# Bidirectional gated linear attention and pooling block with modulated, gated output

A Trainium2 kernel in Tile, and a series of changes to it. Each change is traced through the code, then its result is given.

The kernel normalises and modulates 256 context and 1024 latent tokens, runs four heads of bidirectional gated linear attention, a four-group window-pooling branch and two sigmoid gates, then merges the branches and projects the result with `w_out`. Most fp32 operands of the projections are split into a float32r high part and a low part, so that TensorE accumulates three products per tile in PSUM; several later projections use a seven-product block scheme in `block_product`, whose weight sums are built on VectorE. ScalarE applies activations and evacuates PSUM, VectorE does elementwise work and scans, GpSimd does powers and memsets, and the sync queue moves data, with intermediate results parked in DRAM tiles. Each SBUF tile made by `T` belongs to a tag with a fixed number of slots in `BUFS`, and the PSUM banks are shared by tag in `BANKS`. Tile derives all semaphores from the accesses and gives a slot on only after the earlier tile's last access.

## The kernel

This version passes the check below.

~~~python
from contextlib import ExitStack
import numpy as np
import concourse.bass as bass
import concourse.tile as tile
from concourse import mybir
from concourse._compat import with_exitstack
F32 = mybir.dt.float32
F32R = mybir.dt.float32r
U8 = mybir.dt.uint8
AF = mybir.ActivationFunctionType
ALU = mybir.AluOpType
P = 128
D = 1024
KT = D // P
L = 1024
LC = 256
NH = 4
HALF = 512
CPH = HALF // P
INV_NORM = 1.0 / 16.0
EPS = 1e-6
LEVELS = (64, 32, 16, 8, 4, 2, 1)
WINDOWS = (2, 4, 8, 16)
PAD = 8
O_Q, O_K, O_V, O_ZA, O_LR, O_UB, O_ZB, O_GA, O_GB = 0, 512, 1024, 2048, 3072, 3104, 4128, 5152, 6176
R_C, R_CC, R_BSH, R_BSC, R_NG, R_PS, R_BF, R_BB, R_GG, N_ROWS = 0, 8, 16, 24, 32, 40, 48, 52, 56, 58
C_ID, C_ONE, C_M, C_CNT, N_CONST = 0, 128, 256, 258, 284
BUFS = dict(h=32, wr=2, wh=4, wl=4, z=2, t8=1, lr=4, s2=8, sw=2, v=8, qk=8, bx=2, A=2, kt=2, S=6, S0=4, on=1,
            tb=4, dec=4, r2=4)
BANKS = dict(pj=3, sc=2, o=1, st=1, tr=1)
@with_exitstack
def hybrid_kernel(ctx: ExitStack, tc: tile.TileContext, x, ctx_in, rows, w_mod, b_gate_row,
                  w_in, w_up_f, w_up_b, w_pool, w_a, w_b, w_out, fin_g, consts, masks, rope, out):
    nc = tc.nc
    sb = ctx.enter_context(tc.tile_pool(name="sb", bufs=1))
    ps = ctx.enter_context(tc.tile_pool(name="ps", bufs=1, space=bass.MemoryType.PSUM))
    dr = ctx.enter_context(tc.tile_pool(name="dr", bufs=1, space=bass.MemoryType.DRAM))
    n_tiles = [0]
    def T(tag, shape, dt=F32):
        n_tiles[0] += 1
        return sb.tile(shape, dt, name=f"{tag}_{n_tiles[0]}", tag=tag, bufs=BUFS[tag])
    def PT(tag):
        n_tiles[0] += 1
        return ps.tile([P, HALF], F32, name=f"p{tag}_{n_tiles[0]}", tag=tag, bufs=BANKS[tag])
    def const(name, shape, dt=F32):
        return sb.tile(shape, dt, name=name)
    def act(out, in_, func=AF.Copy, **kw):
        return nc.scalar.activation(out, in_, func, **kw)
    def tt(out, a, b, op):
        return nc.vector.tensor_tensor(out=out, in0=a, in1=b, op=op)
    def ts(out, a, s1, op0, s2=None, op1=None):
        if op1 is None:
            return nc.vector.tensor_scalar(out=out, in0=a, scalar1=s1, scalar2=None, op0=op0)
        return nc.vector.tensor_scalar(out=out, in0=a, scalar1=s1, scalar2=s2, op0=op0, op1=op1)
    def stt(out, a, s, b, op0, op1):
        return nc.vector.scalar_tensor_tensor(out=out, in0=a, scalar=s, in1=b, op0=op0, op1=op1)
    def mm(out, lhsT, rhs, start, stop):
        return nc.tensor.matmul(out, lhsT=lhsT, rhs=rhs, start=start, stop=stop)
    def load(out, in_):
        return nc.sync.dma_start(out=out, in_=in_)
    def split(hi, lo, src):
        act(hi, src)
        tt(lo, src, hi.bitcast(F32), ALU.subtract)
    def chunks(ap, n=P):
        return ap.rearrange("p (c n) -> p c n", n=n)
    cst = const("cst", [P, N_CONST])
    load(cst, consts)
    ident = cst[:, C_ID:C_ID + P]
    ones = cst[:, C_ONE:C_ONE + P]
    m_lo = cst[:, C_M:C_M + 1]
    m_sgn = cst[:, C_M + 1:C_M + 2]
    rows_sb = T("on", [N_ROWS, P])
    load(rows_sb, rows)
    cols = const("cols", [P, N_ROWS])
    pcol = PT("tr")
    nc.tensor.transpose(pcol[:, :N_ROWS], rows_sb, ident[:N_ROWS, :N_ROWS])
    silc = const("silc", [P, KT, 2])
    act(silc.rearrange("p k s -> p s k"), chunks(pcol[:, R_C:R_C + 16], KT), AF.Silu)
    act(cols, pcol[:, :N_ROWS])
    b1 = const("b1", [P, KT])
    ts(b1, cols[:, R_BSC:R_BSC + KT], 1.0, ALU.add)
    mhalf = const("mhalf", [P, 1])
    nc.vector.memset(mhalf, -0.5)
    msk = const("msk", [P, len(LEVELS), P], U8)
    pow_in = const("pow_in", [P, 10])
    rstd0 = const("rstd0", [P, 10])
    ssq = const("ssq", [P, 10, 2])
    junk = T("A", [P, HALF])
    xs = [None] * 10
    def load_x(t, tags):
        src = ctx_in[t * P:(t + 1) * P] if t < 2 else x[(t - 2) * P:(t - 1) * P]
        xs[t] = [T(tags[dh], [P, HALF]) for dh in range(2)]
        for dh in range(2):
            load(xs[t][dh], src[:, dh * HALF:(dh + 1) * HALF])
    def normalise(t):
        for dh in range(2):
            act(junk, xs[t][dh], AF.Square, accum_out=ssq[:, t, dh:dh + 1])
        tt(pow_in[:, t:t + 1], ssq[:, t, 0:1], ssq[:, t, 1:2], ALU.add)
        ts(pow_in[:, t:t + 1], pow_in[:, t:t + 1], 1.0 / D, ALU.mult, EPS, ALU.add)
        nc.gpsimd.tensor_tensor(out=rstd0[:, t:t + 1], in0=pow_in[:, t:t + 1], in1=mhalf, op=ALU.pow)
        for dh in range(2):
            ts(xs[t][dh], xs[t][dh], rstd0[:, t:t + 1], ALU.mult)
    def load_half(g):
        for t in range(4):
            load_x(2 + g * 4 + t, [("v", "qk")[g]] * 2)
        for t in range(4):
            normalise(2 + g * 4 + t)
    def low_rank_weights():
        wraw = T("wr", [P, KT, 32])
        load(wraw, w_in[:, O_LR:O_LR + 32].rearrange("(k p) n -> p k n", p=P))
        wlh, wll = T("wh", [P, KT, 32], F32R), T("wl", [P, KT, 32], F32R)
        split(wlh, wll, wraw)
        wlr = T("z", [P, KT, 2, 2, 2, 16], F32R)
        for d in range(2):
            for part, srcw in enumerate((wlh, wll)):
                for rep in range(2):
                    act(wlr[:, :, d, part, rep, :], srcw[:, :, d * 16:(d + 1) * 16].bitcast(F32))
        wup = T("wr", [P, HALF])
        for rep in range(4):
            load(wup[rep * 16:(rep + 1) * 16], w_up_f)
            load(wup[64 + rep * 16:64 + (rep + 1) * 16], w_up_b)
        wup_hi, wup_lo = T("lr", [P, HALF], F32R), T("lr", [P, HALF], F32R)
        split(wup_hi, wup_lo, wup)
        return wlr, wup_hi, wup_lo
    sA = const("sA", [P, KT, 2])
    shA = const("shA", [P, KT, 2])
    pmt = PT("o")
    sil4 = const("sil4", [P, KT, 4])
    nc.gpsimd.memset(sil4, 0.0)
    act(sil4[:, :, 0:2], silc)
    cs4 = const("cs4", [P, KT, 4], F32R)
    split(cs4[:, :, 0:2], cs4[:, :, 2:4], silc)
    for b in range(4):
        s_, half_ = b % 2, b // 2
        c0 = s_ * D + half_ * HALF
        pm = PT("st" if b % 2 else "tr")
        if b == 2:
            wlr, wup_hi, wup_lo = low_rank_weights()
            for t in range(2):
                load_x(t, ["S0", "S0"])
            for t in range(2):
                normalise(t)
        for kt in range(KT):
            w = T("h", [P, HALF])
            load(w, w_mod[kt * P:(kt + 1) * P, c0:c0 + HALF])
            if kt % 2 == 0:
                mm(pm[:4], sil4[:, kt, :], w, kt == 0, kt == KT - 1)
                continue
            hi, lo = T("wh", [P, HALF], F32R), T("wl", [P, HALF], F32R)
            split(hi, lo, w)
            mm(pm[:4], cs4[:, kt, :], hi, kt == 0, False)
            mm(pm[:4], cs4[:, kt, :], lo, False, kt == KT - 1)
        mrow = T("on", [4, HALF])
        act(mrow, pm[:4])
        for i in range(4):
            nc.tensor.transpose(pmt[:, b * 16 + i * 4:b * 16 + i * 4 + 4], mrow[:, i * P:(i + 1) * P], ident[:4, :4])
        mv = chunks(pmt[:, b * 16:b * 16 + 16], 4)
        ks = slice(half_ * 4, half_ * 4 + 4)
        col4 = lambda ap: chunks(ap, 1).to_broadcast([P, 4, 2])
        if s_ == 0:
            tt(shA[:, ks, :], mv[:, :, 2:4], col4(cols[:, R_BSH + half_ * 4:R_BSH + half_ * 4 + 4]), ALU.add)
            tt(shA[:, ks, :], shA[:, ks, :], mv[:, :, 0:2], ALU.add)
        else:
            tt(sA[:, ks, :], mv[:, :, 2:4], col4(b1[:, ks]), ALU.add)
            tt(sA[:, ks, :], sA[:, ks, :], mv[:, :, 0:2], ALU.add)
            tt(sA[:, ks, :], sA[:, ks, :], col4(cols[:, R_NG + half_ * 4:R_NG + half_ * 4 + 4]), ALU.mult)
    def modulate(kt, t0, n, c, ptag):
        pt = PT(ptag)
        for i in range(n // P):
            nc.tensor.transpose(pt[:, i * P:(i + 1) * P],
                                xs[t0 + i][kt // 4][:, (kt % 4) * P:(kt % 4 + 1) * P], ident)
        return pt[:, :n], sA[:, kt, c:c + 1], shA[:, kt, c:c + 1]
    hc = [None] * KT
    for kt in range(KT):
        if kt % 2 == 0:
            hc2 = T("s2", [P, 2, LC])
        hc[kt] = hc2[:, kt % 2, :]
        pt, sc_c, sh_c = modulate(kt, 0, LC, 1, "pj" if kt % 2 else "sc")
        act(hc[kt], pt, AF.Identity, scale=sc_c, bias=sh_c)
    hH = [[None] * KT for _ in range(2)]
    hL = [[None] * KT for _ in range(2)]
    def latent_half(g):
        for kt in range(KT):
            hH[g][kt], hL[g][kt] = T("h", [P, HALF], F32R), T("h", [P, HALF], F32R)
            pt, sc_c, sh_c = modulate(kt, 2 + g * 4, HALF, 0, "sc")
            hf = T("kt", [P, HALF])
            if kt % 2:
                act(hf, pt, AF.Identity, scale=sc_c, bias=sh_c)
                act(hH[g][kt], hf)
            else:
                act(hH[g][kt], pt, AF.Identity, scale=sc_c, bias=sh_c)
                ts(hf, pt, sc_c, ALU.mult, sh_c, ALU.add)
            tt(hL[g][kt], hf, hH[g][kt].bitcast(F32), ALU.subtract)
    def wslot(src, shape, col_scale=None):
        _, nk, n = shape
        per = HALF // n
        parts = []
        with tc.high_priority():
            raw = T("wr", shape)
            load(raw, src)
            if col_scale is not None:
                tt(raw, raw, col_scale.rearrange("p (k n) -> p k n", k=1).to_broadcast(shape), ALU.mult)
            for k0 in range(0, nk, per):
                kn = min(per, nk - k0)
                hi, lo = T("wh", [P, kn, n], F32R), T("wl", [P, kn, n], F32R)
                split(hi, lo, raw[:, k0:k0 + kn, :])
                parts += [(hi[:, i, :], lo[:, i, :]) for i in range(kn)]
        return parts
    def wcols(w, c0, n=P):
        return w[:, c0:c0 + n].rearrange("(k p) n -> p k n", p=P)
    def wquad(w, c0, col_scale=None):
        parts = []
        for kh in range(2):
            src = w[kh * HALF:(kh + 1) * HALF, c0:c0 + 256]
            parts += wslot(src.rearrange("(k p) n -> p k n", p=P), [P, 4, 256], col_scale)
        return parts
    def proj_t(w, rhs_hi, rhs_lo, n):
        pt = PT("pj")
        nk = len(w)
        for k in range(nk):
            whi, wlo = w[k]
            mm(pt[:, :n], whi, rhs_hi[k], k == 0, False)
            mm(pt[:, :n], whi, rhs_lo[k], False, False)
            mm(pt[:, :n], wlo, rhs_hi[k], False, k == nk - 1)
        return pt
    def proj_n(w, lhs_hi, lhs_lo, tok):
        pt = PT("pj")
        for k in range(KT):
            whi, wlo = w[k]
            mm(pt[:, :256], lhs_hi[k][:, tok], whi, k == 0, False)
            mm(pt[:, :256], lhs_hi[k][:, tok], wlo, False, False)
            mm(pt[:, :256], lhs_lo[k][:, tok], whi, False, k == KT - 1)
        return pt
    R = [None] * 3
    def low_rank(seg, rh, rl):
        n = LC if seg == 0 else HALF
        pt = PT("pj")
        for k in range(KT):
            wl_k = wlr[:, k].rearrange("p d a r n -> p (d a r n)")
            if seg == 0:
                mm(pt[:, :n], wl_k.bitcast(F32), rh[k], k == 0, k == KT - 1)
            else:
                mm(pt[:, :n], wl_k, rh[k], k == 0, False)
                mm(pt[:, :n], wl_k, rl[k], False, k == KT - 1)
        hi_t, t_t = T("sw", [P, HALF], F32R), T("sw", [P, HALF])
        act(hi_t[:, :n], pt[:, :n])
        act(t_t[:, :n], pt[:, :n], scale=m_lo)
        R[seg] = T("lr", [P, HALF], F32R)
        stt(R[seg][:, :n], hi_t[:, :n].bitcast(F32), m_sgn, t_t[:, :n], ALU.mult, ALU.add)
    def gate_in(pt, h, d, seg, n):
        rr = R[seg][64 * d:64 * d + 64, :n]
        for i, w in enumerate((wup_hi, wup_lo)):
            mm(pt, w[64 * d:64 * d + 64, h * P:(h + 1) * P], rr, i == 0, i == 1)
        return cols[:, R_BF + 4 * d + h:R_BF + 4 * d + h + 1]
    def scan(out, src, init):
        nc.vector.tensor_tensor_scan(out=out, data0=ones[:, :out.shape[-1]], data1=src, initial=init,
                                     op0=ALU.mult, op1=ALU.add)
    S0 = [None] * NH
    def ctx_gates():
        e = T("t8", [P, NH, 2, LC])
        xm = [T("bx", [P, 2, 2, LC]) for _ in range(2)]
        for h in range(NH):
            pt = PT("o")
            for d in range(2):
                pd = pt[:, d * LC:(d + 1) * LC]
                bcol = gate_in(pd, h, d, 0, LC)
                act(e[:, h, d, :], pd, AF.Abs, bias=bcol)
                ts(xm[h // 2][:, h % 2, d, :], pd, bcol, ALU.add, 0.0, ALU.min)
        act(e, e, AF.Exp, scale=-1.0)
        act(e, e, AF.Ln, bias=1.0)
        for h in range(NH):
            ls = xm[h // 2][:, h % 2]
            tt(ls, ls, e[:, h], ALU.subtract)
            for c in range(2):
                c0, c1 = c * P, (c + 1) * P
                scan(e[:, h, 0, c0:c1], ls[:, 0, c0:c1], e[:, h, 0, c0 - 1:c0] if c else 0.0)
            scan(e[:, h, 1, 1:P], ls[:, 1, 0:P - 1], 0.0)
            scan(e[:, h, 1, P:LC], ls[:, 1, P - 1:LC - 1], e[:, h, 1, P - 1:P])
        nc.gpsimd.memset(e[:, :, 1, 0:1], 0.0)
        return e
    def transpose_k(src, tag):
        pt = PT("tr")
        for i in range(CPH):
            nc.tensor.transpose(pt[:, i * P:(i + 1) * P], src[:, i * P:(i + 1) * P], ident)
        kT = T(tag, [P, CPH, P])
        act(kT, chunks(pt))
        return kT
    def ctx_weights(src, shape):
        n_ctx[0] += 1
        w = T("z" if n_ctx[0] % 3 == 2 else "wr", shape)
        load(w, src)
        return w
    n_ctx = [0]
    def ctx_proj(h):
        wk = ctx_weights(wcols(w_in, O_K + h * P), [P, KT, P])
        pc = PT("pj")
        for k in range(KT):
            mm(pc[:, :LC], wk[:, k, :], hc[k], k == 0, k == KT - 1)
        kc = T("s2", [P, LC])
        act(kc, pc[:, :LC])
        vc = T("S", [P, 2, 256])
        pv = chunks(PT("pj"), 256)
        wv = []
        for kh in range(2):
            src = w_in[kh * HALF:(kh + 1) * HALF, O_V + h * 256:O_V + (h + 1) * 256]
            wv.append(ctx_weights(src.rearrange("(k p) n -> p k n", p=P), [P, 4, 256]))
        for t in range(2):
            for k in range(KT):
                mm(pv[:, t, :], hc[k][:, t * P:(t + 1) * P], wv[k // 4][:, k % 4, :], k == 0, k == KT - 1)
        act(vc, pv)
        return kc, vc
    def ctx_state(h, kc, vc):
        bc, xc = e_ctx[:, h, 0, :], e_ctx[:, h, 1, :]
        kk = T("bx", [P, 2, LC])
        tt(kk[:, 0, :], bc[:, LC - 1:LC].to_broadcast([P, LC]), bc, ALU.subtract)
        act(kk[:, 0, :], kk[:, 0, :], AF.Exp, scale=INV_NORM)
        act(kk[:, 1, :], xc, AF.Exp, scale=INV_NORM)
        tt(kk, kk, kc.rearrange("p (d n) -> p d n", d=1).to_broadcast([P, 2, LC]), ALU.mult)
        kT = transpose_k(kk.rearrange("p d n -> p (d n)"), "on")
        pt = PT("st")
        for d in range(2):
            for c in range(2):
                mm(pt[:, d * 256:(d + 1) * 256], kT[:, d * 2 + c, :], vc[:, c, :], c == 0, c == 1)
        S0[h] = T("S0", [P, 2, 256])
        act(S0[h], chunks(pt, 256))
    def rope_apply(pt, hf, scale):
        q = T("qk", [P, HALF])
        act(q, pt, scale=scale)
        sw = T("sw", [P, HALF])
        for a in range(2):
            for b in range(2):
                o = a * 64 + b * 32
                i = a * 64 + (1 - b) * 32
                load(sw[o:o + 32], q[i:i + 32])
        sl = slice(hf * HALF, (hf + 1) * HALF)
        tt(q, q, cosT[:, sl], ALU.mult)
        tt(sw, sw, sinT[:, sl], ALU.mult)
        tt(q, q, sw, ALU.add)
        return q
    def head_proj(h):
        st = {"q": [None, None], "k": [None, None], "v": []}
        wv = wquad(w_in, O_V + h * 256)
        for t in range(8):
            if t % 2 == 0:
                vt = T("v", [P, 2, 256])
            pt = proj_n(wv, hH[t // CPH], hL[t // CPH], slice((t % CPH) * P, (t % CPH + 1) * P))
            act(vt[:, t % 2, :], pt[:, :256])
            st["v"].append(vt[:, t % 2, :])
        wk = wslot(wcols(w_in, O_K + h * P), [P, KT, P])
        for hf in range(2):
            st["k"][hf] = rope_apply(proj_t(wk, hH[hf], hL[hf], HALF), hf, 1.0)
        wq = wslot(wcols(w_in, O_Q + h * P), [P, KT, P])
        for hf in range(2):
            st["q"][hf] = rope_apply(proj_t(wq, hH[hf], hL[hf], HALF), hf, float(P) ** -0.5)
        return st
    def gates(h):
        e, xm, tb = [None, None], [None, None], [None, None]
        for hf in (1, 0):
            e[hf] = T("bx", [P, 2, HALF])
            xm[hf] = [T("s2", [P, HALF]) for _ in range(2)]
            for d in range(2):
                pt = PT("pj")
                bcol = gate_in(pt, h, d, hf + 1, HALF)
                act(e[hf][:, d, :], pt, AF.Abs, bias=bcol)
                ts(xm[hf][d], pt, bcol, ALU.add, 0.0, ALU.min)
        for hf in (1, 0):
            act(e[hf], e[hf], AF.Exp, scale=-1.0)
        for hf in (1, 0):
            act(e[hf], e[hf], AF.Ln, bias=1.0)
        for hf in (1, 0):
            for d in range(2):
                tt(xm[hf][d], xm[hf][d], e[hf][:, d, :], ALU.subtract)
            bt, xt = e[hf][:, 0, :], e[hf][:, 1, :]
            for c in range(CPH):
                c0, c1 = c * P, (c + 1) * P
                scan(xt[:, c0 + 1:c1], xm[hf][1][:, c0:c1 - 1], 0.0)
                scan(bt[:, c0:c1], xm[hf][0][:, c0:c1], 0.0)
            nc.gpsimd.memset(chunks(xt)[:, :, 0:1], 0.0)
            tb[hf] = T("tb", [P, CPH])
            tt(tb[hf], chunks(xt)[:, :, P - 1], chunks(xm[hf][1])[:, :, P - 1], ALU.add)
        return [t[:, 0, :] for t in e], [t[:, 1, :] for t in e], tb
    def scaled_exp(dst, src, k):
        act(dst, src, AF.Exp, scale=INV_NORM)
        tt(dst, dst, k, ALU.mult)
    def level_scores(hl, li, A, q, k, B, X):
        nb = HALF // (2 * hl)
        Bv, Xv = chunks(B, 2 * hl), chunks(X, 2 * hl)
        bm = Bv[:, :, hl - 1:hl].to_broadcast([P, nb, hl])
        xm = Xv[:, :, hl:hl + 1].to_broadcast([P, nb, hl])
        eq = T("s2", [P, HALF])
        eqv = chunks(eq, 2 * hl)
        tt(eqv[:, :, hl:], Bv[:, :, hl:], bm, ALU.subtract)
        tt(eqv[:, :, :hl], xm, Xv[:, :, :hl], ALU.subtract)
        scaled_exp(eq, eq, q)
        ek = k
        if hl > 1:
            ek = T("s2", [P, HALF])
            ekv = chunks(ek, 2 * hl)
            tt(ekv[:, :, :hl], bm, Bv[:, :, :hl], ALU.subtract)
            tt(ekv[:, :, hl:], Xv[:, :, hl:], xm, ALU.subtract)
            scaled_exp(ek, ek, k)
        pl = PT("sc")
        for c in range(CPH):
            cs = slice(c * P, (c + 1) * P)
            mm(pl[:, cs], ek[:, cs], eq[:, cs], True, True)
        nc.vector.copy_predicated(A, msk[:, li:li + 1, :].to_broadcast([P, CPH, P]), chunks(pl))
    def gla(h, st):
        q, k, v = st["q"], st["k"], st["v"]
        B, X, TB = gates(h)
        wz = [wslot(wcols(w_in, O_ZA + h * 256 + m * P), [P, KT, P]) for m in range(2)]
        ga = [T("z", [P, L + 2 * PAD]) for _ in range(2)]
        for m in range(2):
            for hf in range(2):
                act(ga[m][:, hf * HALF:(hf + 1) * HALF], proj_t(wz[m], hH[hf], hL[hf], HALF))
            act(ga[m][:, :L], ga[m][:, :L], AF.Silu)
        ST = [T("S", [P, 2, 256]) for _ in range(6)]
        slots = [t[:, i, :] for t in ST for i in range(2)]
        Sb = slots[:7] + [S0[h][:, 1, :]]
        Sf = [S0[h][:, 0, :]] + slots[7:11] + slots[:3]
        dec = [None, None]
        for hf in (1, 0):
            dec[hf] = T("dec", [P, 2, CPH])
            act(dec[hf][:, 0, :], chunks(B[hf])[:, :, P - 1], AF.Exp, scale=INV_NORM)
            act(dec[hf][:, 1, :], TB[hf], AF.Exp, scale=INV_NORM)
        for hf in (1, 0):
            kb = T("s2", [P, HALF])
            scaled_exp(kb, X[hf], k[hf])
            kT = transpose_k(kb, "kt")
            for c in range(CPH - 1, -1, -1):
                ch = hf * CPH + c
                if ch == 0:
                    continue
                if c % 2 == 1:
                    pt = chunks(PT("st"), 256)
                mm(pt[:, c % 2, :], kT[:, c, :], v[ch], True, True)
                stt(Sb[ch - 1], Sb[ch], dec[hf][:, 1, c:c + 1], pt[:, c % 2, :], ALU.mult, ALU.add)
        for hf in range(2):
            A = T("A", [P, CPH, P])
            pd = PT("sc")
            for c in range(CPH):
                cs = slice(c * P, (c + 1) * P)
                mm(pd[:, cs], k[hf][:, cs], q[hf][:, cs], True, True)
            stt(A, chunks(pd), 2.0, ident.rearrange("p (c n) -> p c n", c=1).to_broadcast([P, CPH, P]),
                ALU.mult, ALU.mult)
            for li, hl in enumerate(LEVELS):
                level_scores(hl, li, A, q[hf], k[hf], B[hf], X[hf])
            qf = T("s2", [P, HALF])
            scaled_exp(qf, B[hf], q[hf])
            qb = T("s2", [P, HALF])
            tt(chunks(qb), chunks(TB[hf], 1).to_broadcast([P, CPH, P]), chunks(X[hf]), ALU.subtract)
            scaled_exp(qb, qb, q[hf])
            kf = T("s2", [P, HALF])
            tt(chunks(kf), chunks(B[hf])[:, :, P - 1:P].to_broadcast([P, CPH, P]), chunks(B[hf]), ALU.subtract)
            scaled_exp(kf, kf, k[hf])
            kT = transpose_k(kf, "kt")
            for c in range(CPH):
                ch = hf * CPH + c
                if ch == 7:
                    continue
                if c % 2 == 0:
                    pt = chunks(PT("st"), 256)
                mm(pt[:, c % 2, :], kT[:, c, :], v[ch], True, True)
                stt(Sf[ch + 1], Sf[ch], dec[hf][:, 0, c:c + 1], pt[:, c % 2, :], ALU.mult, ALU.add)
            for cp in range(2):
                po = chunks(PT("o"), 256)
                on = T("on", [P, 2, 256])
                r2 = T("r2", [P, 3, 2])
                for j in range(2):
                    c = cp * 2 + j
                    ch = hf * CPH + c
                    cs = slice(c * P, (c + 1) * P)
                    mm(po[:, j, :], A[:, c, :], v[ch], True, False)
                    mm(po[:, j, :], qf[:, cs], Sf[ch], False, False)
                    mm(po[:, j, :], qb[:, cs], Sb[ch], False, True)
                    act(on[:, j, :], po[:, j, :], AF.Square, accum_out=r2[:, 0, j:j + 1])
                ts(r2[:, 1, :], r2[:, 0, :], 1.0 / 256, ALU.mult, EPS, ALU.add)
                nc.gpsimd.tensor_tensor(out=r2[:, 2, :], in0=r2[:, 1, :], in1=mhalf.to_broadcast([P, 2]), op=ALU.pow)
                for j in range(2):
                    act(on[:, j, :], po[:, j, :], scale=r2[:, 2, j:j + 1])
                ptr = PT("tr")
                for m in range(2):
                    for j in range(2):
                        nc.tensor.transpose(ptr[:, m * 256 + j * P:m * 256 + (j + 1) * P],
                                            on[:, j, m * P:(m + 1) * P], ident)
                for m in range(2):
                    ch = hf * CPH + cp * 2
                    gs = ga[m][:, ch * P:(ch + 2) * P]
                    stt(gs, ptr[:, m * 256:(m + 1) * 256], cols[:, R_GG + m:R_GG + m + 1], gs,
                        ALU.mult, ALU.mult)
        for m in range(2):
            load(ga_dram[2 * h + m], ga[m][:, :L])
    low_rank(0, hc, None)
    kv = [ctx_proj(0)]
    load_half(0)
    e_ctx = ctx_gates()
    latent_half(0)
    load_half(1)
    kv.append(ctx_proj(1))
    low_rank(1, hH[0], hL[0])
    latent_half(1)
    ctx_state(0, *kv[0])
    ctx_state(1, *kv[1])
    kv.append(ctx_proj(2))
    low_rank(2, hH[1], hL[1])
    kv.append(ctx_proj(3))
    ctx_state(2, *kv[2])
    ctx_state(3, *kv[3])
    msk_f = T("t8", [P, len(LEVELS), P])
    load(msk_f, masks)
    nc.vector.tensor_copy(msk, msk_f)
    rope_t = T("t8", [P, 2, L])
    load(rope_t, rope)
    cosT, sinT = rope_t[:, 0, :], rope_t[:, 1, :]
    ga_dram = [dr.tile([P, L], F32, name=f"ga{i}") for i in range(2 * NH)]
    st = head_proj(0)
    for h in range(NH):
        gla(h, st)
        if h + 1 < NH:
            st = head_proj(h + 1)
    def pool_gate(g):
        zb = [[None, None], [None, None]]
        for m in range(2):
            wz = wslot(wcols(w_in, O_ZB + g * 256 + m * P), [P, KT, P])
            for hf in range(2):
                zb[m][hf] = T("qk", [P, HALF])
                act(zb[m][hf], proj_t(wz, hH[hf], hL[hf], HALF), AF.Silu)
        return zb
    OPS = ("R11", "T2", "T3", "T1", "R21", "T4", "R22")
    gb_dram = [{n: dr.tile([P, HALF], F32, name=f"gb{g}_{n}") for n in OPS} for g in range(4)]
    cnt0 = [C_CNT + sum(WINDOWS[:g]) - g for g in range(4)]
    def pool_pad():
        u = T("t8", [P, 2, L + 2 * PAD])
        nc.gpsimd.memset(u[:, :, :PAD], 0.0)
        nc.gpsimd.memset(u[:, :, PAD + L:], 0.0)
        return u
    def pool_u(g):
        u = pool_pad()
        for m in range(2):
            wu = wslot(wcols(w_in, O_UB + g * 256 + m * P), [P, KT, P])
            for hf in range(2):
                act(u[:, m, PAD + hf * HALF:PAD + (hf + 1) * HALF], proj_t(wu, hH[hf], hL[hf], HALF))
        return u
    def pool_diff(g, u):
        w = WINDOWS[g]
        half = w // 2
        s = [T("z", [P, L + 2 * PAD]) for _ in range(2)]
        a, b = 1, PAD + L + 7
        tt(s[0][:, a:b], u[:, a - 1:b - 1], u[:, a:b], ALU.add)
        cur, step = 0, 1
        while step * 2 < w:
            a, b = a + step, b - step
            tt(s[1 - cur][:, a:b], s[cur][:, a - step:b - step], s[cur][:, a + step:b + step], ALU.add)
            cur, step = 1 - cur, step * 2
        sv = s[cur][:, PAD:PAD + L]
        for c0, n, t0 in ((cnt0[g], half, 0), (cnt0[g] + half, half - 1, L - half + 1)):
            if n:
                tt(sv[:, t0:t0 + n], sv[:, t0:t0 + n], cst[:, c0:c0 + n], ALU.mult)
        stt(sv, sv, 1.0 / w, u[:, PAD:PAD + L], ALU.mult, ALU.subtract)
        res = []
        for hf in range(2):
            res.append((T("s2", [P, HALF], F32R), T("s2", [P, HALF], F32R)))
            split(*res[hf], sv[:, hf * HALF:(hf + 1) * HALF])
        return res
    def block_values(g, r11, r12, r22, r21):
        dst = gb_dram[g]
        load(dst["R11"], r11)
        load(dst["R22"], r22)
        load(dst["R21"], r21)
        tt(r11, r12, r11, ALU.subtract)
        load(dst["T1"], r11)
        tt(r12, r22, r12, ALU.subtract)
        load(dst["T3"], r12)
        tt(r22, r22, r11, ALU.subtract)
        load(dst["T2"], r22)
        tt(r21, r21, r22, ALU.subtract)
        load(dst["T4"], r21)
    def pool_mix(g, d, zb):
        wp = wslot(w_pool[g].rearrange("(k p) n -> p k n", p=P), [P, 2, 256])
        for m in range(2):
            kt = 2 * g + m
            wpm = [tuple(t[:, m * P:(m + 1) * P] for t in pair) for pair in wp]
            for hf in range(2):
                pt = proj_t(wpm, [d[i][hf][0] for i in range(2)], [d[i][hf][1] for i in range(2)], HALF)
                z_ = zb[m][hf]
                stt(z_, pt, cols[:, R_PS + kt:R_PS + kt + 1], z_, ALU.mult, ALU.mult)
        block_values(g, zb[0][0], zb[0][1], zb[1][1], zb[1][0])
    t8_row = [None]
    def slot2(tag, dt=F32R):
        if tag == "bx":
            big = T("bx", [P, 2, HALF], dt)
            return big[:, 0, :], big[:, 1, :]
        if tag == "t8":
            if t8_row[0] is None:
                t8_row[0] = T("t8", [P, 2, L + 2 * PAD], dt)
                row = t8_row[0][:, 0, :]
            else:
                row, t8_row[0] = t8_row[0][:, 1, :], None
            return row[:, :HALF], row[:, HALF:L]
        if tag == "z":
            big = T("z", [P, L + 2 * PAD], dt)
            return big[:, :HALF], big[:, HALF:L]
        return T(tag, [P, HALF], dt), T(tag, [P, HALF], dt)
    def half(ap, hf):
        return ap[:, hf * HALF:(hf + 1) * HALF]
    def f(t):
        return t.bitcast(F32)
    def block_operands(o, val):
        def put(n, v):
            if n not in o:
                o[n] = slot2(tags[n])
                split(*o[n], v)
        r11, r12, r22, r21, tags = val
        put("R11", r11)
        tt(r11, r12, r11, ALU.subtract)
        tt(r12, r22, r12, ALU.subtract)
        put("R22", r22)
        tt(r22, r22, r11, ALU.subtract)
        put("R21", r21)
        tt(r21, r21, r22, ALU.subtract)
        for n, v in (("T2", r22), ("T3", r12), ("T1", r11), ("T4", r21)):
            put(n, v)
        return o
    def operands_h(g, tags, temps):
        k0, k1 = 2 * g, 2 * g + 1
        o = {"R11": (hH[0][k0], hL[0][k0]), "R21": (hH[0][k1], hL[0][k1]), "R22": (hH[1][k1], hL[1][k1])}
        val = [T(t, [P, HALF]) for t in temps]
        for v, (hf, kt) in zip(val, ((0, k0), (1, k0), (1, k1), (0, k1))):
            tt(v, f(hH[hf][kt]), f(hL[hf][kt]), ALU.add)
        return block_operands(o, val + [tags])
    def operands_dram(src, tags):
        o = {}
        for n in OPS:
            raw = T("qk", [P, HALF])
            load(raw, src[n])
            o[n] = slot2(tags[n])
            split(*o[n], raw)
        return o
    n_pieces = [0]
    piece_tag = ["h"]
    def block_weights(w, c0):
        raw = [T("wr", [P, 4, 256]) for _ in range(2)]
        for j in range(2):
            load(raw[j], w[:, c0:c0 + 256].rearrange("(g j p) n -> j p g n", j=2, p=P)[j])
        (l11, l21), (l12, l22) = [(r[:, :, :P], r[:, :, P:]) for r in raw]
        def piece():
            n_pieces[0] += 1
            th, tl = (("wh", "wl"), ("wh", "wl"), (piece_tag[0],) * 2)[n_pieces[0] % 3]
            return T(th, [P, 4, P], F32R), T(tl, [P, 4, P], F32R)
        res = {}
        def put(n, v):
            res[n] = piece()
            split(*res[n], v)
        put("L11", l11)
        s1 = T("on", [P, 4, P])
        tt(s1, l21, l22, ALU.add)
        tt(l21, l11, l21, ALU.subtract)
        tt(l11, s1, l11, ALU.subtract)
        put("S2", l11)
        put("S3", l21)
        put("S1", s1)
        put("L12", l12)
        tt(l12, l12, l11, ALU.subtract)
        put("L22", l22)
        put("S4", l12)
        return res
    PRODUCTS = (("L11", "R11"), ("S2", "T2"), ("S3", "T3"), ("S1", "T1"), ("L12", "R21"), ("L22", "T4"), ("S4", "R22"))
    BANK_CYCLE = ("pj", "sc", "pj", "sc", "pj")
    n_banks = [0]
    def block_product(w, c0, ops, outs, post, by_rows=False, pre=None):
        with tc.high_priority():
            wt = block_weights(w, c0)
        if pre:
            pre()
        (o11, o12), (o21, o22) = outs
        def part(pt, i, g):
            (a_hi, a_lo), (x_hi, x_lo) = wt[PRODUCTS[i][0]], ops[g][PRODUCTS[i][1]]
            mm(pt, a_hi[:, g, :], x_hi, g == 0, False)
            mm(pt, a_hi[:, g, :], x_lo, False, False)
            mm(pt, a_lo[:, g, :], x_hi, False, g == 3)
        def take(pt, i):
            if i == 0:
                act(o11, pt)
            elif i == 1:
                tt(o12, o11, pt, ALU.add)
            elif i == 2:
                tt(o21, o12, pt, ALU.add)
            elif i == 3:
                tt(o22, o21, pt, ALU.add)
                tt(o12, o12, pt, ALU.add)
                post(1, 1)
            elif i == 4:
                tt(o11, o11, pt, ALU.add)
                post(0, 0)
            elif i == 5:
                tt(o21, o21, pt, ALU.add)
                post(1, 0)
            else:
                tt(o12, o12, pt, ALU.add)
                post(0, 1)
        if by_rows:
            banks = [PT(t) for t in ("pj", "pj", "pj", "sc", "sc", "o", "st")]
            for g in range(4):
                for i in range(7):
                    part(banks[i], i, g)
            for i in range(7):
                take(banks[i], i)
            return
        for i in range(7):
            n_banks[0] += 1
            pt = PT(BANK_CYCLE[n_banks[0] % 5])
            for g in range(4):
                part(pt, i, g)
            take(pt, i)
    h_tags = {"T2": ["v"] * 4, "T3": ["lr", "lr", "S0", "S0"], "T1": ["S", "S", "S", "A"], "T4": ["bx", "bx", "kt", "sw"]}
    h_ops = []
    order = (3, 2, 1, 0)
    def pool_gate_blocks(g, by_rows=False):
        outs = [[T("qk", [P, HALF]) for _ in range(2)] for _ in range(2)]
        block_product(w_in, O_ZB + g * 256, h_ops, outs,
                      lambda m, hf: act(outs[m][hf], outs[m][hf], AF.Silu), by_rows)
        return outs
    def pool_u_blocks(g, by_rows=False):
        u = pool_pad()
        outs = [[u[:, m, PAD + hf * HALF:PAD + (hf + 1) * HALF] for hf in range(2)] for m in range(2)]
        block_product(w_in, O_UB + g * 256, h_ops, outs, lambda m, hf: None, by_rows)
        return u
    def add_h_ops():
        k = len(h_ops)
        h_ops.append(operands_h(k, {n: t[k] for n, t in h_tags.items()},
                                ("A", "A", "sw", "sw") if k < 3 else ("wh", "wh", "wl", "wl")))
    def out_tiles(tag="s2"):
        return [[T(tag, [P, HALF]) for _ in range(2)] for _ in range(2)]
    sg_dram = [[dr.tile([P, L], F32, name=f"sg{i}_{m}") for m in range(KT)] for i in range(2)]
    def gate_pair(i, mp, tag="s2"):
        outs = out_tiles(tag)
        def post(m, hf):
            act(outs[m][hf], outs[m][hf], AF.Sigmoid)
            load(half(sg_dram[i][2 * mp + m], hf), outs[m][hf])
        block_product(w_in, (O_GB, O_GA)[i] + mp * 256, h_ops, outs, post)
    zb, u = pool_gate(order[0]), pool_u(order[0])
    for i, g in enumerate(order):
        d = [pool_diff(g, u[:, m, :]) for m in range(2)]
        if i == 0:
            zb_next = pool_gate(order[1])
            u = pool_u(order[1])
        elif i < 3:
            zb_next, u = pool_gate_blocks(order[i + 1]), pool_u_blocks(order[i + 1])
        else:
            gate_pair(0, 0, "h")
        pool_mix(g, d, zb)
        if i == 0:
            for k in range(4):
                add_h_ops()
        zb = zb_next
    piece_tag[0] = "qk"
    def release_order(tags):
        return [tags[n][g] for n in OPS for g in range(4)]
    def op_tags(lists):
        return {n: [lists[g][i] for g in range(4)] for i, n in enumerate(OPS)}
    freed = release_order(dict(h_tags, R11=["h"] * 4, R21=["h"] * 4, R22=["h"] * 4))
    b_tags = op_tags([["h"] * 4 + ["t8"] * 2 + ["z"], freed[:7], freed[7:14], freed[14:21]])
    spare = freed[21:]
    mb_dram = [dr.tile([P, L], F32, name=f"mb{m}") for m in range(KT)]
    gate = T("z", [P, L + 2 * PAD])[:, :D]
    nc.gpsimd.memset(gate, 0.0)
    load(gate[0:1, :], b_gate_row)
    def gb_operands(g):
        return operands_dram(gb_dram[g], {n: b_tags[n][g] for n in OPS})
    gb_ops = []
    for i in range(2):
        for mp in range(4):
            if (i, mp) != (0, 0):
                gate_pair(i, mp)
            if (i, mp) == (1, 1):
                gb_ops.append(gb_operands(0))
    gb_ops += [gb_operands(g) for g in range(1, 4)]
    def pool_out(mp):
        outs, sg = out_tiles(), {}
        def pre():
            for m, hf in ((1, 1), (0, 0), (1, 0), (0, 1)):
                sg[m, hf] = T("qk", [P, HALF])
                load(sg[m, hf], half(sg_dram[0][2 * mp + m], hf))
        def post(m, hf):
            tt(outs[m][hf], outs[m][hf], sg[m, hf], ALU.mult)
            load(half(mb_dram[2 * mp + m], hf), outs[m][hf])
        block_product(w_b, mp * 256, gb_ops, outs, post, mp == 0, pre)
    for mp in range(4):
        pool_out(mp)
    freed = release_order(b_tags)
    ga_tags, rest = spare + freed[:9], freed[9:]
    mb_tags, rest = rest[:2], rest[2:]
    gaH = [[None] * KT for _ in range(2)]
    gaL = [[None] * KT for _ in range(2)]
    for kt in range(KT):
        for hf in range(2):
            pair = slot2(ga_tags[2 * kt + hf])
            raw = T("qk", [P, HALF])
            load(raw, half(ga_dram[kt], hf))
            split(*pair, raw)
            gaH[hf][kt], gaL[hf][kt] = pair
    merged = []
    for m in range(KT):
        o = [T("s2", [P, HALF]) for _ in range(2)] if m < 4 else slot2(rest.pop(0), F32)
        wy = wslot(wcols(w_a, m * P), [P, KT, P])
        mb = slot2(mb_tags[m % 2], F32)
        for hf in range(2):
            sg = T("qk", [P, HALF])
            load(sg, half(sg_dram[1][m], hf))
            load(mb[hf], half(mb_dram[m], hf))
            tt(o[hf], sg, proj_t(wy, gaH[hf], gaL[hf], HALF), ALU.mult)
            tt(o[hf], o[hf], mb[hf], ALU.add)
        merged.append(o)
        if m < 4:
            for kt in (2 * m, 2 * m + 1):
                for hf in range(2):
                    wgt = T("qk", [P, HALF])
                    load(wgt, half(w_mod[kt * P:(kt + 1) * P, 2 * D:], hf))
                    stt(half(gate, hf), wgt, silc[:, kt, 0:1], half(gate, hf), ALU.mult, ALU.add)
        elif m == 4:
            for hf in range(2):
                pt = PT("tr")
                mm(pt, ones, half(gate, hf), True, True)
                act(half(gate, hf), pt)
    mH = [[None] * KT for _ in range(2)]
    mL = [[None] * KT for _ in range(2)]
    for m in range(KT):
        for hf in range(2):
            mH[hf][m], mL[hf][m] = slot2(ga_tags[2 * m + hf])
            split(mH[hf][m], mL[hf][m], merged[m][hf])
    rest += mb_tags
    y = [slot2(rest.pop(0), F32) for t in range(KT)]
    for t in range(KT):
        for dh in range(2):
            load(y[t][dh], x[t * P:(t + 1) * P, dh * HALF:(dh + 1) * HALF])
    fg = T("z", [P, L + 2 * PAD])[:, :D]
    load(fg, fin_g.partition_broadcast(P))
    yss = const("yss", [P, KT, 4])
    yst = const("yst", [P, KT, 3])
    def finish(t):
        ts(yst[:, t, 1:2], yss[:, t, 3:4], 1.0 / D, ALU.mult, yst[:, t, 0:1], ALU.add)
        nc.gpsimd.tensor_tensor(out=yst[:, t, 2:3], in0=yst[:, t, 1:2], in1=mhalf, op=ALU.pow)
        for dh in range(2):
            act(y[t][dh], y[t][dh], scale=yst[:, t, 2:3])
            load(out[t * P:(t + 1) * P, dh * HALF:(dh + 1) * HALF], y[t][dh])
    for c in range(4):
        cs = slice(c * 256, (c + 1) * 256)
        wo = wquad(w_out, c * 256, gate[:, cs])
        for t in range(KT):
            hf = t // CPH
            pt = proj_n(wo, mH[hf], mL[hf], slice((t % CPH) * P, (t % CPH + 1) * P))
            yv = y[t][c // 2][:, (c % 2) * 256:(c % 2 + 1) * 256]
            tt(yv, yv, pt[:, :256], ALU.add)
            sq = T("s2", [P, 256])
            act(sq, yv, AF.Square, accum_out=yss[:, t, c:c + 1])
            tt(yv, yv, fg[:, cs], ALU.mult)
            if c == 2:
                nc.vector.tensor_reduce(out=yst[:, t, 0:1], in_=yss[:, t, :3], op=ALU.add, axis=mybir.AxisListType.X)
                ts(yst[:, t, 0:1], yst[:, t, 0:1], 1.0 / D, ALU.mult, EPS, ALU.add)
            if c == 3:
                finish(t)
def shape_constants():
    cst = np.zeros((P, N_CONST), np.float32)
    cst[:, C_ID:C_ID + P] = np.eye(P)
    cst[:, C_ONE:C_ONE + P] = 1.0
    lo_row = (np.arange(P) // 16) % 2
    cst[:, C_M] = lo_row
    cst[:, C_M + 1] = 1 - 2 * lo_row
    c0 = C_CNT
    for w in WINDOWS:
        h = w // 2
        cst[:, c0:c0 + h] = w / (np.arange(h) + h)
        t = np.arange(L - h + 1, L)
        cst[:, c0 + h:c0 + w - 1] = w / (L - t + h)
        c0 += w - 1
    i = np.arange(P)
    masks = np.zeros((P, len(LEVELS), P), np.float32)
    for n, h in enumerate(LEVELS):
        same = (i[:, None] // (2 * h)) == (i[None, :] // (2 * h))
        other = (i[:, None] // h) != (i[None, :] // h)
        masks[:, n, :] = same & other
    nf = 32
    freqs = (np.float32(10000.0) ** (-np.arange(nf, dtype=np.float32) / nf)).astype(np.float32)
    t = np.arange(L)
    row, col = (t // 64).astype(np.float32), (t % 64).astype(np.float32)
    rope = np.zeros((P, 2, L), np.float32)
    for a, pos in enumerate((row, col)):
        ang = (pos[None, :] * freqs[:, None]).astype(np.float32)
        for b in range(2):
            sl = slice(a * 64 + b * 32, a * 64 + b * 32 + 32)
            rope[sl, 0] = np.cos(ang)
            rope[sl, 1] = np.sin(ang) * (1 if b else -1)
    return cst, masks, rope
def kernel(**inputs):
    import concourse.bacc as bacc
    from concourse.bass_utils import run_bass_kernel_spmd
    def get(name):
        return np.ascontiguousarray(inputs[name])
    b_mod = get("b_mod")[0]
    rows = np.concatenate([
        get("c").reshape(8, P), get("c_ctx").reshape(8, P), b_mod[:2 * D].reshape(16, P),
        get("norm_g").reshape(8, P), get("pool_scale").reshape(8, P), get("b_gate_f").reshape(4, P),
        get("b_gate_b").reshape(4, P), get("gla_norm_g").reshape(2, P)], axis=0)
    cst, masks, rope = shape_constants()
    arrays = {
        "x": get("x")[0], "ctx": get("ctx")[0], "rows": rows, "w_mod": get("w_mod")[0],
        "b_gate_row": np.ascontiguousarray(b_mod[2 * D:]).reshape(1, D), "w_in": get("w_in")[0],
        "w_up_f": get("w_gate_up_f")[0], "w_up_b": get("w_gate_up_b")[0], "w_pool": get("w_pool")[0],
        "w_a": get("w_branch_a")[0], "w_b": get("w_branch_b")[0], "w_out": get("w_out")[0],
        "fin_g": get("final_norm_g"), "consts": cst, "masks": masks, "rope": rope,
    }
    nc = bacc.Bacc("TRN2", target_bir_lowering=False, num_devices=1)
    args = [nc.dram_tensor(n, a.shape, mybir.dt.from_np(a.dtype), kind="ExternalInput").ap()
            for n, a in arrays.items()]
    args.append(nc.dram_tensor("out", (L, D), F32, kind="ExternalOutput").ap())
    with tile.TileContext(nc) as tc:
        hybrid_kernel(tc, *args)
    r = run_bass_kernel_spmd(nc, [arrays], core_ids=[0])
    return r.results[0]["out"].reshape(1, L, D)
~~~

## The check

Each version is built for the chip and then run in the instruction-level simulator with its race detector on. The run must end, and the outputs must be finite and agree with the reference within bounds. A version can fail by a data race (a PSUM bank conflict among them), a semaphore race, a deadlock, NaN or inf, wrong values, a read of memory that it has not written, or a refusal by the build. The simulator fills memory that was never written with NaN and refuses most reads of bytes that still belong to an earlier tile. Tile gives a tile its slot at its first write; tiles of one tag take their slots in the order in which the code first writes them, while other ready work may be reordered; a deadlock over slots is found when the kernel is built.

## Change 1, to the kernel above

~~~diff
--- before.py
+++ after.py
@@ -1,4 +1,4 @@
-from contextlib import ExitStack
+from contextlib import ExitStack, nullcontext
 import numpy as np
 import concourse.bass as bass
 import concourse.tile as tile
@@ -25,7 +25,7 @@
 O_Q, O_K, O_V, O_ZA, O_LR, O_UB, O_ZB, O_GA, O_GB = 0, 512, 1024, 2048, 3072, 3104, 4128, 5152, 6176
 R_C, R_CC, R_BSH, R_BSC, R_NG, R_PS, R_BF, R_BB, R_GG, N_ROWS = 0, 8, 16, 24, 32, 40, 48, 52, 56, 58
 C_ID, C_ONE, C_M, C_CNT, N_CONST = 0, 128, 256, 258, 284
-BUFS = dict(h=32, wr=2, wh=4, wl=4, z=2, t8=1, lr=4, s2=8, sw=2, v=8, qk=8, bx=2, A=2, kt=2, S=6, S0=4, on=1,
+BUFS = dict(h=32, wr=2, wh=4, wl=4, z=2, t8=1, lr=5, s2=8, sw=2, v=8, qk=8, bx=2, A=2, kt=2, S=6, S0=4, on=1,
             tb=4, dec=4, r2=4)
 BANKS = dict(pj=3, sc=2, o=1, st=1, tr=1)
 @with_exitstack
~~~

The change gives the `lr` tag five slots instead of four in `BUFS` and imports `nullcontext` beside `ExitStack`. Two things are to be checked: whether all SBUF tiles and constants still fit in a partition with the added `lr` slot, and whether the `lr` tiles holding `wup_hi`, `wup_lo`, `R` and the later `T3` operands each get a slot only after its earlier tile's last read.

With `lr=5`, the tags whose largest tile is 2,048 B hold 86 slots, 176,128 B per partition. `wr` and `bx` add 16,384 B, `z` two slots of 4,160 B, `t8` 8,320 B, and `tb`, `dec` and `r2` 384 B. The constants, each rounded up to 32 B, add 3,264 B. The sum is 212,800 B. The Trainium skill's SBUF page leaves 224 − 16, about 208 KiB, so everything fits, though barely.

The first five `lr` tiles are `wup_hi`, `wup_lo` and `R[0]` to `R[2]`, now one slot each. `R[0]` is last read in `ctx_gates`, the other four by the `gate_in` matmuls of `gates(3)`. The next four are the `T3` pairs of groups 0 and 1, written by `add_h_ops` after `gla(3, st)`. A slot passes on only after its tile's accessors, and no `gate_in` matmul reads a `T3` operand, so no release waits on a later `lr` tile. The slots change hands after the last reads.

Verdict: it passes the check.

Result: the version passed the check.

## Change 2, to the kernel above

~~~diff
--- before.py
+++ after.py
@@ -764,26 +764,39 @@
     gate = T("z", [P, L + 2 * PAD])[:, :D]
     nc.gpsimd.memset(gate, 0.0)
     load(gate[0:1, :], b_gate_row)
+    def gate_pair(i, mp):
+        outs = out_tiles()
+        def post(m, hf):
+            act(outs[m][hf], outs[m][hf], AF.Sigmoid)
+            load(half(sg_dram[i][2 * mp + m], hf), outs[m][hf])
+        block_product(w_in, (O_GB, O_GA)[i] + mp * 256, h_ops, outs, post)
     def gb_operands(g):
         return operands_dram(gb_dram[g], {n: b_tags[n][g] for n in OPS})
     gb_ops = []
     for i in range(2):
         for mp in range(4):
-            if (i, mp) != (0, 0):
-                gate_pair(i, mp)
+            gate_pair(i, mp)
             if (i, mp) == (1, 1):
                 gb_ops.append(gb_operands(0))
+            if (i, mp) == (1, 1):
+                gb_ops.append(gb_operands(0))
+            for hf in range(2):
+                kt = i * 4 + mp
+                wgt = T("qk", [P, HALF])
+                load(wgt, half(w_mod[kt * P:(kt + 1) * P, 2 * D:], hf))
+                stt(half(gate, hf), wgt, silc[:, kt, 0:1], half(gate, hf), ALU.mult, ALU.add)
     gb_ops += [gb_operands(g) for g in range(1, 4)]
+    def sig_tiles(i, mp):
+        sg = [[T("qk", [P, HALF]) for _ in range(2)] for _ in range(2)]
+        for m, hf in ((1, 1), (0, 0), (1, 0), (0, 1)):
+            load(sg[m][hf], half(sg_dram[i][2 * mp + m], hf))
+        return sg
     def pool_out(mp):
-        outs, sg = out_tiles(), {}
-        def pre():
-            for m, hf in ((1, 1), (0, 0), (1, 0), (0, 1)):
-                sg[m, hf] = T("qk", [P, HALF])
-                load(sg[m, hf], half(sg_dram[0][2 * mp + m], hf))
+        outs, sg = out_tiles(), sig_tiles(0, mp)
         def post(m, hf):
-            tt(outs[m][hf], outs[m][hf], sg[m, hf], ALU.mult)
+            tt(outs[m][hf], outs[m][hf], sg[m][hf], ALU.mult)
             load(half(mb_dram[2 * mp + m], hf), outs[m][hf])
-        block_product(w_b, mp * 256, gb_ops, outs, post, mp == 0, pre)
+        block_product(w_b, mp * 256, gb_ops, outs, post, by_rows=mp == 0)
     for mp in range(4):
         pool_out(mp)
     freed = release_order(b_tags)
~~~

The change redefines `gate_pair` locally, calls it for all eight pairs, adds a second `gb_operands(0)` append and `w_mod` accumulation to that loop, and loads sigmoid tiles before `block_product` through `sig_tiles`. Two things are to be checked: whether `gb_ops` holds one operand set per group, in order, with obtainable slots, and whether each `w_mod` term enters `gate` exactly once.

At `(1, 1)` the loop appends `gb_operands(0)` twice, so `gb_ops` has five entries and `gb_ops[1]` is group 0 again. `b_tags` gives group 0 four `h` pairs, one `t8` tile and one `z` tile. The first set takes 8 `h` slots, and `h_ops` keeps the other 24 until `gate_pair(1, 3)`. It also takes the single `t8` slot and, beside `gate`, the second `z` slot.

The second set's seven `raw` tiles therefore cannot be split and hold 7 of 8 `qk` slots. In `gate_pair(1, 2)`, `S3` is piece 80, and 80 % 3 = 2 puts it in `qk`: its high part takes the eighth slot, its low part gets none. Both `wr` tiles stay held, `gate_pair(1, 3)` cannot load weights, `h_ops` never ends, and no `h` slot frees for the second set. The circle is closed.

`gate` receives every `w_mod` term in this loop and again under `if m < 4:`. That doubling would show only in values; the deadlock is found earlier, at build.

Verdict: it deadlocks.

Result: the version deadlocked.

~~~text
DeadlockException: Deadlock detected!
Tile wr_1476_7868 (needed by I-7870, InstDMACopy from kernel.py::60) is waiting for a slot of tag 'wr' of pool 'sb' (bufs=2); all of that tag's slots are held by wr_1446_7714, wr_1447_7715.
Tile h_1424_7668 (needed by I-7670, InstActivation from kernel.py::48) is waiting for a slot of tag 'h' of pool 'sb' (bufs=32); all of that tag's slots are held by h_126_548, h_127_549, h_130_559, h_131_560, h_134_570, h_135_571, h_138_581, h_139_582, h_1407_7630, h_1408_7631, h_1410_7636, h_1411_7637, h_1413_7642, h_1414_7643, h_1416_7648, h_1417_7649, h_142_592, h_143_593, h_146_603, h_147_604, h_150_614, h_151_615, h_154_625, h_155_626, h_181_750, h_182_751, h_189_772, h_190_773, h_197_794, h_198_795, h_205_816, h_206_817.
[cut]
~~~

## Change 3, to the kernel above

~~~diff
--- before.py
+++ after.py
@@ -666,11 +666,9 @@
     PRODUCTS = (("L11", "R11"), ("S2", "T2"), ("S3", "T3"), ("S1", "T1"), ("L12", "R21"), ("L22", "T4"), ("S4", "R22"))
     BANK_CYCLE = ("pj", "sc", "pj", "sc", "pj")
     n_banks = [0]
-    def block_product(w, c0, ops, outs, post, by_rows=False, pre=None):
+    def block_product(w, c0, ops, outs, post, by_rows=False):
         with tc.high_priority():
             wt = block_weights(w, c0)
-        if pre:
-            pre()
         (o11, o12), (o21, o22) = outs
         def part(pt, i, g):
             (a_hi, a_lo), (x_hi, x_lo) = wt[PRODUCTS[i][0]], ops[g][PRODUCTS[i][1]]
@@ -728,15 +726,6 @@
         k = len(h_ops)
         h_ops.append(operands_h(k, {n: t[k] for n, t in h_tags.items()},
                                 ("A", "A", "sw", "sw") if k < 3 else ("wh", "wh", "wl", "wl")))
-    def out_tiles(tag="s2"):
-        return [[T(tag, [P, HALF]) for _ in range(2)] for _ in range(2)]
-    sg_dram = [[dr.tile([P, L], F32, name=f"sg{i}_{m}") for m in range(KT)] for i in range(2)]
-    def gate_pair(i, mp, tag="s2"):
-        outs = out_tiles(tag)
-        def post(m, hf):
-            act(outs[m][hf], outs[m][hf], AF.Sigmoid)
-            load(half(sg_dram[i][2 * mp + m], hf), outs[m][hf])
-        block_product(w_in, (O_GB, O_GA)[i] + mp * 256, h_ops, outs, post)
     zb, u = pool_gate(order[0]), pool_u(order[0])
     for i, g in enumerate(order):
         d = [pool_diff(g, u[:, m, :]) for m in range(2)]
@@ -745,8 +734,6 @@
             u = pool_u(order[1])
         elif i < 3:
             zb_next, u = pool_gate_blocks(order[i + 1]), pool_u_blocks(order[i + 1])
-        else:
-            gate_pair(0, 0, "h")
         pool_mix(g, d, zb)
         if i == 0:
             for k in range(4):
@@ -760,30 +747,46 @@
     freed = release_order(dict(h_tags, R11=["h"] * 4, R21=["h"] * 4, R22=["h"] * 4))
     b_tags = op_tags([["h"] * 4 + ["t8"] * 2 + ["z"], freed[:7], freed[7:14], freed[14:21]])
     spare = freed[21:]
+    sg_dram = [[dr.tile([P, L], F32, name=f"sg{i}_{m}") for m in range(KT)] for i in range(2)]
     mb_dram = [dr.tile([P, L], F32, name=f"mb{m}") for m in range(KT)]
+    def out_tiles():
+        return [[T("s2", [P, HALF]) for _ in range(2)] for _ in range(2)]
     gate = T("z", [P, L + 2 * PAD])[:, :D]
     nc.gpsimd.memset(gate, 0.0)
     load(gate[0:1, :], b_gate_row)
+    def gate_pair(i, mp):
+        outs = out_tiles()
+        def post(m, hf):
+            act(outs[m][hf], outs[m][hf], AF.Sigmoid)
+            load(half(sg_dram[i][2 * mp + m], hf), outs[m][hf])
+        block_product(w_in, (O_GB, O_GA)[i] + mp * 256, h_ops, outs, post)
     def gb_operands(g):
         return operands_dram(gb_dram[g], {n: b_tags[n][g] for n in OPS})
     gb_ops = []
     for i in range(2):
         for mp in range(4):
-            if (i, mp) != (0, 0):
-                gate_pair(i, mp)
+            gate_pair(i, mp)
             if (i, mp) == (1, 1):
                 gb_ops.append(gb_operands(0))
+            if (i, mp) == (1, 1):
+                gb_ops.append(gb_operands(0))
+            for hf in range(2):
+                kt = i * 4 + mp
+                wgt = T("qk", [P, HALF])
+                load(wgt, half(w_mod[kt * P:(kt + 1) * P, 2 * D:], hf))
+                stt(half(gate, hf), wgt, silc[:, kt, 0:1], half(gate, hf), ALU.mult, ALU.add)
     gb_ops += [gb_operands(g) for g in range(1, 4)]
+    def sig_tiles(i, mp):
+        sg = [[T("qk", [P, HALF]) for _ in range(2)] for _ in range(2)]
+        for m, hf in ((1, 1), (0, 0), (1, 0), (0, 1)):
+            load(sg[m][hf], half(sg_dram[i][2 * mp + m], hf))
+        return sg
     def pool_out(mp):
-        outs, sg = out_tiles(), {}
-        def pre():
-            for m, hf in ((1, 1), (0, 0), (1, 0), (0, 1)):
-                sg[m, hf] = T("qk", [P, HALF])
-                load(sg[m, hf], half(sg_dram[0][2 * mp + m], hf))
+        outs, sg = out_tiles(), sig_tiles(0, mp)
         def post(m, hf):
-            tt(outs[m][hf], outs[m][hf], sg[m, hf], ALU.mult)
+            tt(outs[m][hf], outs[m][hf], sg[m][hf], ALU.mult)
             load(half(mb_dram[2 * mp + m], hf), outs[m][hf])
-        block_product(w_b, mp * 256, gb_ops, outs, post, mp == 0, pre)
+        block_product(w_b, mp * 256, gb_ops, outs, post, by_rows=mp == 0)
     for mp in range(4):
         pool_out(mp)
     freed = release_order(b_tags)
~~~

The change moves every `gate_pair` call after the pool loop, removes `pre`, loads sigmoids through `sig_tiles`, and adds `w_mod` accumulation and another `gb_operands(0)` append to the gate loop. Two things are to be checked: whether `gate` receives each `w_mod` product exactly once before its broadcast, and whether `gb_ops[g]` is group `g`'s operand set with slots that can be freed in time.

The gate loop adds `kt = i * 4 + mp` for all eight `kt`, and the merge loop still adds `(2 * m, 2 * m + 1)` for `m < 4` before the `ones` matmul. Every `w_mod` product enters `gate` twice. That is a fault of values, seen only in a run.

Two appends at `(1, 1)` make `gb_ops[1]` a second group 0 set. Each set needs 8 `h` slots, one `t8` tile and one `z` tile. The first set fills `h` beside the 24 slots that `h_ops` keeps, takes the one `t8` slot, and shares the two `z` slots with `gate`. The second set's seven `raw` tiles cannot be split and occupy 7 of 8 `qk` slots.

70 pieces precede `gate_pair(1, 2)`, so its `L11` is piece 71, 71 % 3 = 2, tag `qk`. The high part takes the last slot and the low part waits. Both `wr` tiles stay held, `gate_pair(1, 3)` cannot load, `h_ops` stays live, and `h` never frees. The build meets this deadlock before any value exists.

Verdict: it deadlocks.

Result: the version deadlocked.

~~~text
DeadlockException: Deadlock detected!
Tile wr_1448_7720 (needed by I-7722, InstDMACopy from kernel.py::60) is waiting for a slot of tag 'wr' of pool 'sb' (bufs=2); all of that tag's slots are held by wr_1418_7566, wr_1419_7567.
Tile h_1396_7520 (needed by I-7522, InstActivation from kernel.py::48) is waiting for a slot of tag 'h' of pool 'sb' (bufs=32); all of that tag's slots are held by h_126_548, h_127_549, h_130_559, h_131_560, h_134_570, h_135_571, h_1379_7482, h_1380_7483, h_1382_7488, h_1383_7489, h_1385_7494, h_1386_7495, h_1388_7500, h_1389_7501, h_138_581, h_139_582, h_142_592, h_143_593, h_146_603, h_147_604, h_150_614, h_151_615, h_154_625, h_155_626, h_181_750, h_182_751, h_189_772, h_190_773, h_197_794, h_198_795, h_205_816, h_206_817.
[cut]
~~~

## Change 4, to the kernel above

~~~diff
--- before.py
+++ after.py
@@ -666,11 +666,9 @@
     PRODUCTS = (("L11", "R11"), ("S2", "T2"), ("S3", "T3"), ("S1", "T1"), ("L12", "R21"), ("L22", "T4"), ("S4", "R22"))
     BANK_CYCLE = ("pj", "sc", "pj", "sc", "pj")
     n_banks = [0]
-    def block_product(w, c0, ops, outs, post, by_rows=False, pre=None):
+    def block_product(w, c0, ops, outs, post, by_rows=False):
         with tc.high_priority():
             wt = block_weights(w, c0)
-        if pre:
-            pre()
         (o11, o12), (o21, o22) = outs
         def part(pt, i, g):
             (a_hi, a_lo), (x_hi, x_lo) = wt[PRODUCTS[i][0]], ops[g][PRODUCTS[i][1]]
@@ -760,30 +758,46 @@
     freed = release_order(dict(h_tags, R11=["h"] * 4, R21=["h"] * 4, R22=["h"] * 4))
     b_tags = op_tags([["h"] * 4 + ["t8"] * 2 + ["z"], freed[:7], freed[7:14], freed[14:21]])
     spare = freed[21:]
+    sg_dram = [[dr.tile([P, L], F32, name=f"sg{i}_{m}") for m in range(KT)] for i in range(2)]
     mb_dram = [dr.tile([P, L], F32, name=f"mb{m}") for m in range(KT)]
+    def out_tiles():
+        return [[T("s2", [P, HALF]) for _ in range(2)] for _ in range(2)]
     gate = T("z", [P, L + 2 * PAD])[:, :D]
     nc.gpsimd.memset(gate, 0.0)
     load(gate[0:1, :], b_gate_row)
+    def gate_pair(i, mp):
+        outs = out_tiles()
+        def post(m, hf):
+            act(outs[m][hf], outs[m][hf], AF.Sigmoid)
+            load(half(sg_dram[i][2 * mp + m], hf), outs[m][hf])
+        block_product(w_in, (O_GB, O_GA)[i] + mp * 256, h_ops, outs, post)
     def gb_operands(g):
         return operands_dram(gb_dram[g], {n: b_tags[n][g] for n in OPS})
     gb_ops = []
     for i in range(2):
         for mp in range(4):
-            if (i, mp) != (0, 0):
-                gate_pair(i, mp)
+            gate_pair(i, mp)
             if (i, mp) == (1, 1):
                 gb_ops.append(gb_operands(0))
+            if (i, mp) == (1, 1):
+                gb_ops.append(gb_operands(0))
+            for hf in range(2):
+                kt = i * 4 + mp
+                wgt = T("qk", [P, HALF])
+                load(wgt, half(w_mod[kt * P:(kt + 1) * P, 2 * D:], hf))
+                stt(half(gate, hf), wgt, silc[:, kt, 0:1], half(gate, hf), ALU.mult, ALU.add)
     gb_ops += [gb_operands(g) for g in range(1, 4)]
+    def sig_tiles(i, mp):
+        sg = [[T("qk", [P, HALF]) for _ in range(2)] for _ in range(2)]
+        for m, hf in ((1, 1), (0, 0), (1, 0), (0, 1)):
+            load(sg[m][hf], half(sg_dram[i][2 * mp + m], hf))
+        return sg
     def pool_out(mp):
-        outs, sg = out_tiles(), {}
-        def pre():
-            for m, hf in ((1, 1), (0, 0), (1, 0), (0, 1)):
-                sg[m, hf] = T("qk", [P, HALF])
-                load(sg[m, hf], half(sg_dram[0][2 * mp + m], hf))
+        outs, sg = out_tiles(), sig_tiles(0, mp)
         def post(m, hf):
-            tt(outs[m][hf], outs[m][hf], sg[m, hf], ALU.mult)
+            tt(outs[m][hf], outs[m][hf], sg[m][hf], ALU.mult)
             load(half(mb_dram[2 * mp + m], hf), outs[m][hf])
-        block_product(w_b, mp * 256, gb_ops, outs, post, mp == 0, pre)
+        block_product(w_b, mp * 256, gb_ops, outs, post, by_rows=mp == 0)
     for mp in range(4):
         pool_out(mp)
     freed = release_order(b_tags)
~~~

The change removes `pre`, defines `sg_dram`, `out_tiles` and `gate_pair` again after the pool loop, runs all eight pairs there with `w_mod` accumulation and another `gb_operands(0)` append, and adds `sig_tiles`. Two things are to be checked: whether the entries of `gb_ops` match groups 0 to 3 and can all hold slots together, and whether `gate` sums each `w_mod` term exactly once.

After the loop `gb_ops` holds sets for groups 0, 0, 1, 2 and 3, while `part` reads `ops[g]` for `g` 0 to 3. Index 1 is group 0 again and group 3's set is never read. Both group 0 sets are read together in `pool_out`, each with its own `t8` tile, and `t8` has one slot.

The build stalls before that. The first set uses 8 of 32 `h` slots, `h_ops` the other 24, and `gate` and the first set both `z` slots. So the second set's seven `raw` tiles stay unsplit in 7 of 8 `qk` slots. `gate_pair(1, 2)` comes after 77 pieces; its third piece, `S3`, is number 80 and goes to `qk`. Its high part fills the tag and its low part waits. Its two `wr` tiles are not released, `gate_pair(1, 3)` cannot load, `h_ops` never ends, and no `h` slot comes free.

`gate` also sums each term twice, here and under `if m < 4:`, but that needs a run to show and the deadlock prevents one.

Verdict: it deadlocks.

Result: the version deadlocked.

~~~text
DeadlockException: Deadlock detected!
Tile wr_1476_7884 (needed by I-7886, InstDMACopy from kernel.py::60) is waiting for a slot of tag 'wr' of pool 'sb' (bufs=2); all of that tag's slots are held by wr_1446_7730, wr_1447_7731.
Tile h_1424_7684 (needed by I-7686, InstActivation from kernel.py::48) is waiting for a slot of tag 'h' of pool 'sb' (bufs=32); all of that tag's slots are held by h_126_548, h_127_549, h_130_559, h_131_560, h_134_570, h_135_571, h_138_581, h_139_582, h_1407_7646, h_1408_7647, h_1410_7652, h_1411_7653, h_1413_7658, h_1414_7659, h_1416_7664, h_1417_7665, h_142_592, h_143_593, h_146_603, h_147_604, h_150_614, h_151_615, h_154_625, h_155_626, h_181_750, h_182_751, h_189_772, h_190_773, h_197_794, h_198_795, h_205_816, h_206_817.
[cut]
~~~

## Change 5, to the kernel above

~~~diff
--- before.py
+++ after.py
@@ -769,21 +769,30 @@
     gb_ops = []
     for i in range(2):
         for mp in range(4):
-            if (i, mp) != (0, 0):
-                gate_pair(i, mp)
+            gate_pair(i, mp)
             if (i, mp) == (1, 1):
                 gb_ops.append(gb_operands(0))
+            for hf in range(2):
+                kt = i * 4 + mp
+                wgt = T("qk", [P, HALF])
+                load(wgt, half(w_mod[kt * P:(kt + 1) * P, 2 * D:], hf))
+                stt(half(gate, hf), wgt, silc[:, kt, 0:1], half(gate, hf), ALU.mult, ALU.add)
+    for hf in range(2):
+        pt = PT("tr")
+        mm(pt, ones, half(gate, hf), True, True)
+        act(half(gate, hf), pt)
     gb_ops += [gb_operands(g) for g in range(1, 4)]
+    def sig_tiles(i, mp):
+        sg = [[T("qk", [P, HALF]) for _ in range(2)] for _ in range(2)]
+        for m, hf in ((1, 1), (0, 0), (1, 0), (0, 1)):
+            load(sg[m][hf], half(sg_dram[i][2 * mp + m], hf))
+        return sg
     def pool_out(mp):
-        outs, sg = out_tiles(), {}
-        def pre():
-            for m, hf in ((1, 1), (0, 0), (1, 0), (0, 1)):
-                sg[m, hf] = T("qk", [P, HALF])
-                load(sg[m, hf], half(sg_dram[0][2 * mp + m], hf))
+        outs, sg = out_tiles(), sig_tiles(0, mp)
         def post(m, hf):
-            tt(outs[m][hf], outs[m][hf], sg[m, hf], ALU.mult)
+            tt(outs[m][hf], outs[m][hf], sg[m][hf], ALU.mult)
             load(half(mb_dram[2 * mp + m], hf), outs[m][hf])
-        block_product(w_b, mp * 256, gb_ops, outs, post, mp == 0, pre)
+        block_product(w_b, mp * 256, gb_ops, outs, post, by_rows=mp == 0)
     for mp in range(4):
         pool_out(mp)
     freed = release_order(b_tags)
@@ -810,17 +819,6 @@
             tt(o[hf], sg, proj_t(wy, gaH[hf], gaL[hf], HALF), ALU.mult)
             tt(o[hf], o[hf], mb[hf], ALU.add)
         merged.append(o)
-        if m < 4:
-            for kt in (2 * m, 2 * m + 1):
-                for hf in range(2):
-                    wgt = T("qk", [P, HALF])
-                    load(wgt, half(w_mod[kt * P:(kt + 1) * P, 2 * D:], hf))
-                    stt(half(gate, hf), wgt, silc[:, kt, 0:1], half(gate, hf), ALU.mult, ALU.add)
-        elif m == 4:
-            for hf in range(2):
-                pt = PT("tr")
-                mm(pt, ones, half(gate, hf), True, True)
-                act(half(gate, hf), pt)
     mH = [[None] * KT for _ in range(2)]
     mL = [[None] * KT for _ in range(2)]
     for m in range(KT):
~~~

The change runs `gate_pair` for all eight pairs, moves the `gate` accumulation and broadcast from the merge loop to before `pool_out`, and loads sigmoids through `sig_tiles` ahead of `block_product`. Two things are to be checked: whether the `qk` slots suffice when the `sig_tiles` loads precede the weight pieces, and whether `gate` holds the bias and each `w_mod` term exactly once before its broadcast.

`sig_tiles` first-writes four `qk` tiles, then every third weight piece takes two. Four pool calls, the pool loop's pair and eight more pairs make 91 pieces, so `pool_out(0)` has numbers 92 to 98, with `L11`, `S1` and `S4` in `qk`. 4 + 2 + 2 fills the eight slots and `S4` needs two more. After its split, `L11` is read only by product 0's twelve matmuls, which need the four `R11` pairs and their own bank, never `S4`. They are ready work that may go ahead of product 6, and they release two slots. `pool_out(3)` has the same three pieces, with product 0 issued first; `pool_out(1)` and `pool_out(2)` have two, 4 + 4 = 8.

`gate` is zeroed and takes the bias in row 0. `kt = i * 4 + mp` covers 0 to 7 once for each half, and the merge loop's copy is deleted. The `ones` matmul then sums the 128 rows, and `wquad` reads `gate` later. The repeated `gate_pair(0, 0)` rewrites the same sigmoids from unchanged `h_ops`.

Verdict: it passes the check.

Result: the version passed the check.
